# A change to a kernel

A Trainium2 kernel in raw Bass. Each change is traced through the code before it is run; then its result is given, and at the end why.

## The inputs

From the reference program:

~~~python
D_MODEL = 1024
BATCH = 1
SEQ = 512
DEPTH = 2
MIX_A = 512
MLSTM_HEADS = 4
MLSTM_DH = MIX_A // MLSTM_HEADS
MLSTM_CHUNK = 128
CONV_K = 4
MIX_B = D_MODEL - MIX_A
S5_GROUP = 16
S5_GROUPS = MIX_B // S5_GROUP
S5_STATE = 64
DT_MIN = 1e-3
DT_MAX = 1e-1
IN_A = 4 * MIX_A + 2 * MLSTM_HEADS + MIX_B
NSA_HEADS = 16
NSA_KV = 4
NSA_DH = D_MODEL // NSA_HEADS
KV_W = NSA_KV * NSA_DH
CMP_BLOCK = 32
CMP_STRIDE = 16
CMP_HIDDEN = 256
SEL_BLOCK = 64
SEL_TOPK = 16
WINDOW = 512
NSA_QBLOCK = 32
IN_C = D_MODEL + 6 * KV_W + 3 * NSA_HEADS
FORCE = 1e9
REL_BUCKETS = 32
REL_MAX_DIST = 128
MOE_GROUPS = 4
MOE_PER_GROUP = 4
MOE_EXPERTS = MOE_GROUPS * MOE_PER_GROUP
MOE_HIDDEN = 256
MOE_TOPK = 2
N_EVEN = (DEPTH + 1) // 2
N_ODD = DEPTH // 2
EPS = 1e-6
NEG = -1e30
kernel_name = 'hybrid_mlstm_s5_nsa_hmoe'
~~~

The reference program's inputs, by name, type and shape:

~~~text
x: float32 [1, 512, 1024]
c: float32 [1, 1024]
rel_bias: float32 [32, 16]
ada_w: float32 [2, 2, 1024, 3072]
ada_b: float32 [2, 2, 3072]
norm_g: float32 [2, 2, 1024]
final_g: float32 [1024]
a_w_in: float32 [1, 1024, 2568]
a_conv: float32 [1, 4, 1024]
a_b_i: float32 [1, 4]
a_b_f: float32 [1, 4]
a_head_g: float32 [1, 512]
s5_lam_re: float32 [1, 32, 64]
s5_lam_im: float32 [1, 32, 64]
s5_log_dt: float32 [1, 32]
s5_b_re: float32 [1, 32, 64, 16]
s5_b_im: float32 [1, 32, 64, 16]
s5_c_re: float32 [1, 32, 16, 64]
s5_c_im: float32 [1, 32, 16, 64]
s5_d: float32 [1, 32, 16]
s5_glu_w: float32 [1, 32, 16, 16]
s5_glu_b: float32 [1, 32, 16]
a_w_out: float32 [1, 1024, 1024]
n_w_in: float32 [1, 1024, 2608]
n_b_gate: float32 [1, 48]
n_cmp_pos: float32 [1, 2, 32, 64]
n_cmp_w1: float32 [1, 2, 2048, 256]
n_cmp_b1: float32 [1, 2, 256]
n_cmp_w2: float32 [1, 2, 256, 64]
n_cmp_b2: float32 [1, 2, 64]
n_w_out: float32 [1, 1024, 1024]
r_grp_w: float32 [2, 1024, 4]
r_grp_b: float32 [2, 4]
r_exp_w: float32 [2, 1024, 4, 4]
r_exp_b: float32 [2, 4, 4]
e_w_gate: float32 [2, 16, 1024, 256]
e_w_up: float32 [2, 16, 1024, 256]
e_w_down: float32 [2, 16, 256, 1024]
~~~

## The kernel

This version passes the check below. Parts that the changes do not touch are left out, as marked.

~~~python
from contextlib import ExitStack
import numpy as np
import concourse.bass as bass
from concourse import mybir
F32 = mybir.dt.float32
U32 = mybir.dt.uint32
ALU = mybir.AluOpType
ACT = mybir.ActivationFunctionType
AX = mybir.AxisListType
P = 128
T = 512
D = 1024
KD = D // P
# ... lines 14 to 16 left out
G5, S5P, S5C = 32, 64, 16
TAU = 8
NCH = T // TAU
NPW = TAU + 1
NH, NKV, R, DH = 16, 4, 4, 64
# ... lines 22 to 26 left out
EPS = 1e-6
# ... lines 28 to 33 left out
PB = 128
CC = 256
PI = float(np.pi)
C1 = 6.28125
# ... lines 38 to 45 stand in the diff
for _h in range(MH):
    STAGES += [("ml_h", 1 + NT + 2)] + [(f"ada1_{_h + 1}", 1)]
# ... lines 48 to 67 left out
for _n, (_, _i, _b) in enumerate(STEPS):
# ... lines 69 to 87 left out
def expert_chunks(l):
    out = []
# ... lines 90 to 96 stand in the diff
          + expert_chunks(0) + [("nin", 0, 0), ("nin", 0, 1)]
          + [x for c in range(8) for x in (("ada", 3, c), ("nin", 0, c + 2))]
# ... lines 99 to 101 left out
PLACE, LAST = {}, {}
# ... lines 103 to 122 left out
def dims(ap, *free, off=0):
    return bass.AP(tensor=ap.tensor, offset=ap.offset + off, ap=[list(ap.ap[0])] + [list(f) for f in free])
def build(nc, a, onehot, out):
# ... lines 126 to 128 left out
    with ExitStack() as ctx:
# ... lines 130 to 135 left out
        xT = sb("xT", [P, KD, T])
        hT = sb("hT", [P, KD, T])
        mixT = sb("mixT", [P, KD, T])
        arena = sb("arena", [P, 27136])
        ident = sb("ident", [P, P])
        ones = sb("ones", [P, P])
        par = sb("par", [P, 128 + 96])
        mod = sb("mod", [P, 4, 24])
        amul = sb("amul", [P, KD])
        sil = sb("sil", [P, KD])
        rstd = sb("rstd", [P, T])
        small = sb("small", [P, 96])
        def region(start, shape, parts=P, of=arena):
            n = int(np.prod(shape))
            ap = of[0:parts, start:start + n]
            if len(shape) == 1:
                return ap
            letters = "abcde"[:len(shape)]
            return ap.rearrange(f"p ({' '.join(letters)}) -> p {' '.join(letters)}",
                                **{x: s for x, s in zip(letters[1:], shape[1:])})
        Mt = region(0, [G5, P])
        ET = region(4096, [G5, P])
        Vaug = region(4096, [NT, MH, 129])
        F9 = region(8192, [G5, NPW, S5C])
        twc = region(12800, [G5, NCH])
        tws = region(14848, [G5, NCH])
        hmx = region(12800, [NT, MH, P])
        uk = region(16896, [G5, TAU, S5C])
        uk2 = region(16896, [TAU, MA], parts=NCH)
        Gk = region(16896, [G5, P], parts=16)
        ea = region(16896, [G5, NCH])
        za = region(18944, [G5, NCH])
# ... lines 168 to 170 left out
        Ba = region(20992, [G5, S5C])
        Bb = region(21504, [G5, S5C])
        Ca = region(22016, [G5, S5C])
        Cb = region(22528, [G5, S5C])
        Bba = region(23040, [G5, S5C])
        Bbb = region(23552, [G5, S5C])
        pc = region(24064, [G5, NPW])
        ps = region(24352, [G5, NPW])
        pt = region(24640, [G5, NPW])
        crow = region(25088, [2, 4, P])
        lrow = region(26112, [2, P], parts=32)
        s5s = region(26368, [16, G5])
        Ea = region(0, [G5, TAU, S5C], of=mixT[:, :, :].rearrange("p a b -> p (a b)"))
        so = region(0, [NT, MA], of=mixT[:, :, :].rearrange("p a b -> p (a b)"))
        F9f = region(8192, [G5, NPW * S5C])
# ... lines 186 to 214 left out
        Pw = region(20488, [4, T])
# ... lines 216 to 221 stand in the diff
        w2k = region(24968, [2, P])
# ... lines 223 to 226 left out
        tab = region(6144, [NH], parts=33)
# ... lines 228 to 232 left out
        frs = region(4096, [1024], parts=NH)
        osb = region(8192, [NT, D])
        wif = sb("wif", [P, KD, 8])
        gluc = region(7184, [G5, S5C])
        blk = region(7696, [TAU])
        vecs = sb("vecs", [P, 8])
        d5 = sb("d5", [16, G5])
        glub = sb("glub", [P, G5])
# ... lines 241 to 244 left out
        ct1 = region(2 * (T + 3), [T], of=misc)
# ... lines 246 to 249 left out
        sgn = sb("sgn", [P, 1])
        tokn = sb("tokn", [P, NT])
        jj = sb("jj", [P, P])
# ... lines 253 to 255 left out
        wsem = [sem(f"chunk_in{i}") for i in range(NSLOT + NXS)]
# ... lines 257 to 263 stand in the diff
                 "qk_ready", "v_ready", "so_ready", "arg_ready", "dexp_ready", "w_ready", "hm_ready",
                 "mixh_ready", "mix_ready", "x_upd", "dve_chain", "act_chain", "pool_chain", "dbg_out",
# ... lines 266 to 271 left out
        S = {n: sem(n) for n in names}
        xg_in = [sem(f"xg_in{i}") for i in range(4)]
        def bank(stage, i=0):
            return banks[TILE[(stage, i)][0]]
        def wait_full(eng, stage, i=0):
            b, nth = TILE[(stage, i)]
            eng.wait_ge(full[b], nth + 1)
        def wait_bank(eng, stage, i=0):
            b, nth = TILE[(stage, i)]
            if nth:
                eng.wait_ge(free[b], nth)
        def wait_read(eng, stage, i=0):
            b, nth = TILE[(stage, i)]
            eng.wait_ge(free[b], nth + 1)
        def fsem(stage, i=0):
            return full[TILE[(stage, i)][0]]
        def rsem(stage, i=0):
            return free[TILE[(stage, i)][0]]
        block = ctx.enter_context(nc.Block())
        def chunk(kind, m, c):
            s = PLACE[(kind, m, c)][0]
            return ring[:, s, :, :] if s < NSLOT else xring[s - NSLOT]
        @block.sync
        def _(sp):
# ... lines 296 to 320 left out
            for kind, m, c in CHUNKS:
                s, count, former = PLACE[(kind, m, c)]
                if s >= NSLOT and (m, s) not in in_arena:
                    in_arena.add((m, s))
                    sp.wait_ge(S["x_upd"], KD * (2 * m + 1))
                if former:
                    k0, m0, c0 = former
                    if k0 == "cw":
# ... lines 329 to 336 stand in the diff
                w = src[kind](m, c)
                if kind == "ed":
                    dst = dst.rearrange("p k c -> p (k c)").rearrange("p (k c) -> p k c", c=D)
                w = w.rearrange("(p k) c -> p k c" if kind in ("eg", "eu") else "(k p) c -> p k c", p=P)
                sp.dma_start(dst, w).then_inc(wsem[s], 16)
            for t in range(NT):
                sp.wait_ge(S["out_ready"], 2 * t + 2)
                sp.dma_start(out[0, t * P:(t + 1) * P, :], osb[:, t, :]).then_inc(S["out_sem"], 16)
            sp.wait_ge(S["out_sem"], 16 * NT)
        def wait_chunk(eng, kind, m, c):
            s, count, _ = PLACE[(kind, m, c)]
            eng.wait_ge(wsem[s], 16 * count)
# ... lines 349 to 352 left out
        def _(pe):
            mm, tr = nc.tensor.matmul, nc.tensor.transpose
            pe.wait_ge(S["const_ready"], 1)
            pe.wait_ge(S["x_in"], 16 * NT)
# ... lines 357 to 361 left out
            wait_bank(pe, "param")
            pe.wait_ge(S["raw_in"], RAW_IN)
            b = bank("param")
            tr(b[:, 0:128], raw[:, 0, :], ident[:, :])
# ... lines 366 to 371 stand in the diff
                    last = tr(bank("ct", s)[:, t * P:(t + 1) * P], crow[:, s, t, :], ident[:, :])
                last.then_inc(fsem("ct", s), 1)
            for i in range(2):
                wait_bank(pe, "fvec", i)
                if i == 0:
# ... lines 377 to 428 stand in the diff
                    for t in range(NT):
# ... lines 430 to 434 left out
            def ch_proj(stage, kind, m, cs, first=0):
                for n, c in enumerate(cs):
                    wait_chunk(pe, kind, m, c)
                    for j in range(2):
                        i = first + 2 * n + j
                        wait_bank(pe, stage, i)
                        for k in range(KD):
                            last = mm(bank(stage, i)[:, :], chunk(kind, m, c)[:, k, j * P:(j + 1) * P], hT[:, k, :],
                                      start=(k == 0), stop=(k == KD - 1))
# ... lines 444 to 449 stand in the diff
                for q in range(4):
                    last = tr(bank("u2", i)[0:NCH, q * P:(q + 1) * P],
                              dims(Ug[:, 8 * (i // 2), :], [TAU, NCH], off=4 * (i % 2) + q), ident[:, :])
                last.then_inc(fsem("u2", i), 1)
            for g in range(G5):
                if g % 8 == 0:
                    wait_bank(pe, "ut", g // 8)
                    pe.wait_ge(S["uk_ready"], 8)
                last = tr(bank("ut", g // 8)[:, (g % 8) * NCH:(g % 8 + 1) * NCH],
# ... lines 459 to 470 stand in the diff
                    wait_bank(pe, "s5_e1", g // 8)
                    pe.wait_ge(S["ug_ready"], 4)
                    pe.wait_ge(S["et_ready"], 8)
                last = mm(bank("s5_e1", g // 8)[:, (g % 8) * NCH:(g % 8 + 1) * NCH], ET[:, g, :], Ug[:, g, :],
                          start=True, stop=True)
                if g % 8 == 7:
                    last.then_inc(fsem("s5_e1", g // 8), 1)
            for i in range(4):
                wait_bank(pe, "s5_eb", i)
                pe.wait_ge(S["ea_ready"], i + 1)
                mm(bank("s5_eb", i)[:, :], perm[:, :], ea[:, 8 * i:8 * i + 8, :].rearrange("p a b -> p (a b)"),
                   start=True, stop=True).then_inc(fsem("s5_eb", i), 1)
# ... lines 483 to 511 left out
            for i in range(8):
                st, ii = ("s5_k", i) if i < 4 else ("s5_t", i - 4)
# ... lines 514 to 740 left out
            for n in range(NI + 3):
# ... lines 742 to 762 left out
                if n >= 3:
# ... lines 764 to 768 left out
                    if b == 0:
                        half = 128 * (hp % 2)
# ... lines 771 to 792 left out
        def _(act):
            AC = nc.scalar.activation
            cnt = [0]
            def link(ins):
                cnt[0] += 1
                ins.then_inc(S["act_chain"], 1)
                act.wait_ge(S["act_chain"], cnt[0])
# ... lines 800 to 807 left out
            act.wait_ge(S["const_ready"], 1)
            for s, r, ap in rows:
                d(raw[r:r + ap.shape[0], s, :], ap).then_inc(S["raw_in"], 16)
            for half in range(2):
# ... lines 812 to 860 stand in the diff
                AC(rstd[:, :], rstd[:, :], ACT.Sqrt).then_inc(S["sqrt_ready"], 1)
# ... lines 862 to 879 stand in the diff
            AC(grow[:, 2, :], grow[:, 2, :], ACT.Ln, bias=1.0).then_inc(S["act_gate"], 1)
            act.wait_ge(S["arg_ready"], 2)
            AC(grow[:, 1, :], grow[:, 1, :], ACT.Exp).then_inc(S["act_gate"], 1)
            def conv_tile(st, i, n):
                wait_full(act, st, i)
                if n >= 2:
                    act.wait_ge(S["conv_ready"], n - 1)
                AC(cpad[:, n % 2, 3:], bank(st, i)[:, :], ACT.Copy).then_inc(S["cpad_ready"], 1)
                act.wait_ge(S["cpad_ready"], n + 1)
                nc.scalar.nop().then_inc(rsem(st, i), 1)
            def conv_sig(n):
# ... lines 891 to 893 left out
                AC(ct1[:, :], qkT[:, n, :], ACT.Sigmoid).then_inc(S["sig_ready"], 1)
# ... lines 895 to 900 stand in the diff
                   ACT.Copy).then_inc(S["ea_ready"], 1)
                act.wait_ge(S["ea_ready"], i + 1)
                nc.scalar.nop().then_inc(rsem("s5_e1", i), 1)
            for n in range(4, 8):
                conv_tile("qk2", n - 4, n)
# ... lines 906 to 1079 left out
            for i in range(8):
                wait_full(act, "xo", i)
                AC(osb[:, i // 2, (i % 2) * T:(i % 2 + 1) * T], bank("xo", i)[:, :], ACT.Copy).then_inc(S["out_ready"], 1)
        @block.vector
        def _(dve):
            V = nc.vector
            cnt = [0]
            def link(ins):
                cnt[0] += 1
                ins.then_inc(S["dve_chain"], 1)
# ... lines 1090 to 1122 stand in the diff
                link(V.tensor_scalar(t, x, 1.0 / (2 * PI), MAGIC, ALU.mult, ALU.add))
                link(V.tensor_scalar(t, t, MAGIC, None, ALU.subtract))
                for part in (C1, C2, C3):
                    link(V.tensor_scalar(c, t, -part, None, ALU.mult))
                    link(V.tensor_tensor(x, x, c, ALU.add))
                link(V.tensor_scalar(x, x, 3.1415925, -3.1415925, ALU.min, ALU.max))
                link(V.tensor_scalar(c, x, -1.0, None, ALU.mult))
                link(V.tensor_tensor(c, x, c, ALU.max))
# ... lines 1131 to 1136 stand in the diff
            signal(S["dve_s5"])
            dve.wait_ge(S["act_s5"], 4)
# ... lines 1139 to 1155 left out
            link(V.tensor_tensor(t1, t1, t2, ALU.subtract))
# ... lines 1157 to 1168 stand in the diff
            bB = dims(Bbb[:, 0, :], [S5C, G5], [0, TAU], [1, S5C])
            t4 = Mt.rearrange("p g (t c) -> p g t c", t=TAU)
            link(V.tensor_tensor(Ea, pcr, bA, ALU.mult))
# ... lines 1172 to 1232 stand in the diff
            link(V.tensor_scalar(li, bank("gates", 0)[0:4, :], vecs[0:4, 0:1], None, ALU.add))
            signal(rsem("gates", 0))
            wait_full(dve, "gates", 1)
            link(V.tensor_scalar(lf, bank("gates", 1)[0:4, :], vecs[0:4, 1:2], None, ALU.add))
            signal(rsem("gates", 1))
# ... lines 1238 to 1243 stand in the diff
            link(V.tensor_tensor_scan(sc, nM, lf, 0.0, ALU.mult, ALU.add))
            link(V.tensor_tensor(A, li, sc, ALU.subtract))
# ... lines 1246 to 1270 left out
                link(V.tensor_tensor(f2(za[:, sl]), bank("s5_eb", i)[:, :], f2(tws[:, sl]), ALU.mult))
                signal(rsem("s5_eb", i))
# ... lines 1273 to 1291 left out
            dve.wait_ge(S["glu_in"], 16 * TAU)
            for i in range(4):
# ... lines 1294 to 1297 left out
                if i == 0:
                    ada_part(1, 0)
                wait_full(dve, "s5_glu", i)
# ... lines 1301 to 1307 stand in the diff
                sl = slice(8 * i, 8 * i + 8)
                link(V.tensor_tensor(f2(Ug[:, sl]), f2(za[:, sl]), f2(ea[:, sl]), ALU.mult))
                signal(S["ys_ready"])
            for i in range(8):
                st, ii = ("s5_k", i) if i < 4 else ("s5_t", i - 4)
                wait_full(dve, st, ii)
                link(V.tensor_copy(uk2[:, :, 64 * i:64 * i + 64].rearrange("p t (g c) -> p g t c", c=S5C),
                                   bank(st, ii)[0:NCH, :].rearrange("p (g t c) -> p g t c", t=TAU, c=S5C)))
                signal(rsem(st, ii))
# ... lines 1317 to 1655 left out
        def _(pool):
            G = nc.gpsimd
            cnt = [0]
            def link(ins):
                cnt[0] += 1
                ins.then_inc(S["pool_chain"], 1)
                pool.wait_ge(S["pool_chain"], cnt[0])
# ... lines 1663 to 1678 left out
            link(G.iota(tokn[:, :], pattern=[[P, NT]], base=-4096, channel_multiplier=1,
                        allow_small_or_imprecise_dtypes=True))
# ... lines 1681 to 1691 stand in the diff
            pool.wait_ge(S["st_ready"], 1)
# ... lines 1693 to 1700 left out
            pool.dma_start(headg[:, :], a["a_head_g"].rearrange("o g -> (o g)").partition_broadcast(P)).then_inc(S["headg_in"], 16)
# ... lines 1702 to 1747 left out
            pool.dma_start(b2v[:, :], a["n_cmp_b2"][0, 1].partition_broadcast(P)).then_inc(S["nsa_in"], 16)
            pool.dma_start(bng[:, :], a["n_b_gate"][0].partition_broadcast(P)).then_inc(S["nsa_in"], 16)
            pool.wait_ge(S["f_out"], 16)
            pool.wait_ge(S["x_upd"], 2 * KD)
            for p in range(0, P, REP):
                pool.dma_start(biasT[p:p + REP, :, :],
                               bass.AP(tensor=bias_d.tensor, offset=bias_d.offset + P - 1 - p,
                                       ap=[[1023, REP], [REP * 1024, NH], [1, T]])).then_inc(S["bias_in"], 16)
            ada_sums(3)
# ... lines 1757 to 1764 stand in the diff
    ratio = np.log(np.maximum(dist, 1).astype(np.float32) / np.float32(exact)) / np.float32(np.log(MAXD / exact))
# ... lines 1766 to 1768 left out
def kernel(**inputs):
# ... lines 1770 to 1778 left out
    onehot = nc.dram_tensor("in_onehot", [33, 1024], F32, kind="ExternalInput").ap()
# ... lines 1780 to 1783 left out
~~~

## The check

Each version is built for the chip and then run in the instruction-level simulator with its race detector on. The run must end, and the outputs must be finite and agree with the reference within bounds. A version can fail by a data race, a semaphore race, a deadlock, NaN or inf, wrong values, a read of memory that it has not written, or a refusal by the build. The simulator fills memory that was never written with NaN and refuses most reads of bytes that still belong to an earlier tile.

## Change 1, to the kernel above

~~~diff
--- before.py
+++ after.py
@@ -38,8 +38,9 @@
 C2 = float(np.float32(2 * np.pi - C1))
 C3 = float(2 * np.pi - C1 - C2)
 MAGIC = 12582912.0
-STAGES = [("x", KD), ("param", 1), ("ct", 2), ("fvec", 2), ("ada0", 1), ("s5_e", 8), ("s5_g", 8), ("norm0", 1),
-          ("u", 4), ("u2", 8), ("ut", 4), ("gates", 2), ("qk", 4), ("s5_e1", 4), ("s5_eb", 4), ("qk2", 4),
+STAGES = [("x", KD), ("param", 1), ("adap", 1), ("norm0", 1), ("adap", 1), ("ct", 2), ("fvec", 2), ("adap", 2), ("ada0", 1),
+          ("u", 4), ("adap", 2), ("ada0g", 1), ("gates", 2), ("s5_e", 8), ("u2", 8), ("ut", 4), ("s5_g", 8), ("qk", 4),
+          ("s5_e1", 4), ("s5_eb", 4), ("qk2", 4),
           ("s5_zb", 4), ("s5_y", 4), ("v", 8), ("ada1_0", 1), ("s5_glu", 4), ("o", 8), ("s5_k", 4), ("s5_t", 4),
           ("gcol", 1)]
 STAGES += [("ml_h", 4)]
@@ -90,7 +91,8 @@
     for e in range(NI2 + 1):
         out += [(w, l, e) for w in ("eg", "eu") if e < NI2] + [("ed", l, e - 1)] * (e > 0)
     return out
-CHUNKS = ([("ada", 0, c) for c in range(12)] + [("ain", 0, c) for c in (8, 9, 0, 1, 2, 3, 4, 5)]
+CHUNKS = ([("ada", 0, c) for c in range(8)] + [("ain", 0, 8), ("ain", 0, 9)] + [("ada", 0, c) for c in range(8, 12)]
+          + [("ain", 0, c) for c in (0, 1, 2, 3, 4, 5)]
           + [("ada", 1, 0), ("ada", 1, 1), ("ain", 0, 6), ("ain", 0, 7)] + [("ada", 1, c) for c in range(2, 12)]
           + [("aout", 0, 0), ("aout", 0, 1), ("ada", 2, 0), ("ada", 2, 1), ("aout", 0, 2), ("aout", 0, 3)]
           + [("ada", 2, c) for c in range(2, 12)]
@@ -216,6 +218,8 @@
         PTc = region(22536, [4, T])
         Pr = region(16384, [3, 2, T])
         PTr = region(19456, [3, 2, T])
+        arow = region(6160, [2, 2, CC])
+        silz = region(7184, [KD, 32])
         oh = region(5120, [1024], parts=33)
         chid = region(22536, [2, 2, NKV, 32])
         wng = region(24584, [KD, 48])
@@ -257,7 +261,7 @@
         ada_used = sem("ada_used")
         full = [sem(f"bank_full{i}") for i in range(8)]
         free = [sem(f"bank_free{i}") for i in range(8)]
-        names = ["x_in", "raw_in", "small_in", "const_ready", "x_ready", "par_ready", "sil_ready", "mod_ready",
+        names = ["x_in", "raw_in", "dt_in", "c_in", "small_in", "angle", "pool_s5", "twiddle", "rows_ready", "rows_used", "const_ready", "x_ready", "par_ready", "sil_ready", "mod_ready",
                  "pow_ready", "e_ready", "et_ready", "g_ready", "m_in", "sq_ready", "h_part", "h_ready",
                  "uk_ready", "ug_ready", "act_s5", "dve_s5", "ea_ready", "za_ready", "xs_ready", "y_ready",
                  "ys_ready", "glu_in", "glu_ready", "gates_ready", "gcol_ready", "cpad_ready", "conv_ready", "sig_ready",
@@ -329,8 +333,12 @@
                         sp.wait_ge(S["cw_used"], 2 * m0 + c0 + 1)
                     elif k0 == "ada" and m0 == 3:
                         sp.wait_ge(S["ada_sum"], 24 + c0 + 1)
+                    elif k0 == "ada" and m0:
+                        sp.wait_ge(ada_used, 6 + 12 * (m0 - 1) + c0 + 1)
+                    elif k0 == "ada" and c0 % 2:
+                        wait_full(sp, "adap", c0 // 2)
                     elif k0 == "ada":
-                        sp.wait_ge(ada_used, 12 * m0 + c0 + 1)
+                        sp.wait_ge(ada_used, c0 // 2 + 1)
                     else:
                         wait_full(sp, *LAST_TILE[(k0, m0, c0)])
                 dst = chunk(kind, m, c)
@@ -366,6 +374,50 @@
             tr(b[:, 128:224], raw[0:96, 1, :], ident[0:96, 0:96])
             tr(b[:, 224:256], lrow[:, 0, :], ident[0:32, 0:32])
             tr(b[:, 256:288], lrow[:, 1, :], ident[0:32, 0:32]).then_inc(fsem("param"), 1)
+            def ada_rows(q):
+                wait_bank(pe, "adap", q)
+                pe.wait_ge(S["sil_ready"], 1)
+                b = bank("adap", q)
+                for c in (2 * q, 2 * q + 1):
+                    wait_chunk(pe, "ada", 0, c)
+                    o = CC * (c % 2)
+                    for k in range(KD):
+                        g = k % 4
+                        last = mm(b[32 * g:32 * g + 32, o:o + CC], silz[:, k, :], chunk("ada", 0, c)[:, k, :],
+                                  start=(k < 4), stop=(k >= 4), skip_group_check=True)
+                    last.then_inc(fsem("adap", q) if c % 2 else ada_used, 1)
+            def ada_columns(q, stage):
+                if q in (0, 4):
+                    wait_bank(pe, stage)
+                pe.wait_ge(S["rows_ready"], q + 1)
+                for j in range(4):
+                    last = mm(bank(stage)[:, 4 * q + j:4 * q + j + 1], arow[:, q % 2, j // 2, P * (j % 2):P * (j % 2) + P],
+                              ones[:, 0:1], start=True, stop=True)
+                last.then_inc(fsem(stage) if q in (3, 5) else S["rows_used"], 1)
+            def ada(m, chunks, stage, i=0):
+                wait_bank(pe, stage, i)
+                pe.wait_ge(S["sil_ready"], 1)
+                for c in chunks:
+                    w = chunk("ada", m, c)
+                    pe.wait_ge(S["ada_sum"], 12 * (m - 1) + c + 1)
+                    for j in range(2):
+                        last = mm(bank(stage, i)[:, 2 * c + j:2 * c + j + 1], w[:, 0, j * P:(j + 1) * P],
+                                  ones[:, 0:1], start=True, stop=True)
+                    last.then_inc(ada_used, 1)
+                mm(bank(stage, i)[:, 32:33], ones[:, :], sil[:, 0:1], start=True, stop=True).then_inc(fsem(stage, i), 1)
+            def ada_part(m, q):
+                ada(m, (2 * q, 2 * q + 1), f"ada{m}_{q}")
+            def norm(m):
+                wait_bank(pe, f"norm{m}")
+                b = bank(f"norm{m}")
+                for k in range(KD):
+                    pe.wait_ge(S["sq_ready"], KD * m + k + 1)
+                    last = mm(b[:, :], ones[:, :], hT[:, k, :], start=(k == 0), stop=(k == KD - 1))
+                last.then_inc(fsem(f"norm{m}"), 1)
+            ada_rows(0)
+            norm(0)
+            ada_rows(1)
+            pe.wait_ge(S["c_in"], 16 * 4)
             for s in range(2):
                 wait_bank(pe, "ct", s)
                 for t in range(4):
@@ -377,52 +429,12 @@
                     pe.wait_ge(S["oh_in"], 32)
                 mm(bank("fvec", i)[0:NH, :], tab[:, :], oh[:, T * i:T * i + T], start=True,
                    stop=True).then_inc(fsem("fvec", i), 1)
-            def ada(m, chunks, stage, i=0):
-                wait_bank(pe, stage, i)
-                pe.wait_ge(S["sil_ready"], 1)
-                for c in chunks:
-                    w = chunk("ada", m, c)
-                    if m:
-                        pe.wait_ge(S["ada_sum"], 12 * (m - 1) + c + 1)
-                        for j in range(2):
-                            last = mm(bank(stage, i)[:, 2 * c + j:2 * c + j + 1], w[:, 0, j * P:(j + 1) * P],
-                                      ones[:, 0:1], start=True, stop=True)
-                        last.then_inc(ada_used, 1)
-                        continue
-                    wait_chunk(pe, "ada", m, c)
-                    for j in range(2):
-                        for k in range(KD):
-                            last = mm(bank(stage, i)[:, 2 * c + j:2 * c + j + 1], w[:, k, j * P:(j + 1) * P],
-                                      sil[:, k:k + 1], start=(k == 0), stop=(k == KD - 1))
-                    last.then_inc(ada_used, 1)
-                mm(bank(stage, i)[:, 32:33], ones[:, :], sil[:, 0:1], start=True, stop=True).then_inc(fsem(stage, i), 1)
-            def ada_part(m, q):
-                ada(m, (2 * q, 2 * q + 1), f"ada{m}_{q}")
-            def norm(m):
-                wait_bank(pe, f"norm{m}")
-                b = bank(f"norm{m}")
-                for k in range(KD):
-                    pe.wait_ge(S["sq_ready"], KD * m + k + 1)
-                    last = mm(b[:, :], ones[:, :], hT[:, k, :], start=(k == 0), stop=(k == KD - 1))
-                last.then_inc(fsem(f"norm{m}"), 1)
-            ada(0, range(12), "ada0")
-            for g in range(G5):
-                if g % 4 == 0:
-                    wait_bank(pe, "s5_e", g // 4)
-                    pe.wait_ge(S["e_ready"], 1)
-                last = tr(bank("s5_e", g // 4)[:, (g % 4) * P:(g % 4 + 1) * P],
-                          Ea[:, g].rearrange("p a b -> p (a b)"), ident[:, :])
-                if g % 4 == 3:
-                    last.then_inc(fsem("s5_e", g // 4), 1)
-            for g in range(G5):
-                if g % 4 == 0:
-                    wait_bank(pe, "s5_g", g // 4)
-                    pe.wait_ge(S["pow_ready"], 1)
-                last = mm(bank("s5_g", g // 4)[0:16, (g % 4) * P:(g % 4 + 1) * P], Bba[:, g, :],
-                          F9f[:, g, 0:P], start=True, stop=True)
-                if g % 4 == 3:
-                    last.then_inc(fsem("s5_g", g // 4), 1)
-            norm(0)
+            ada_rows(2)
+            ada_columns(0, "ada0")
+            ada_columns(1, "ada0")
+            ada_rows(3)
+            ada_columns(2, "ada0")
+            ada_columns(3, "ada0")
             def tok_proj(stage, kind, m, cs, lhs, nwait=False):
                 for n, c in enumerate(cs):
                     wait_chunk(pe, kind, m, c)
@@ -444,6 +456,24 @@
                         last.then_inc(fsem(stage, i), 1)
             pe.wait_ge(S["h_ready"], KD)
             ch_proj("u", "ain", 0, (8, 9))
+            ada_rows(4)
+            ada_rows(5)
+            ada_columns(4, "ada0g")
+            ada_columns(5, "ada0g")
+            for s in range(2):
+                wait_bank(pe, "gates", s)
+                for k in range(KD):
+                    last = mm(bank("gates", s)[0:4, :], wif[:, k, 4 * s:4 * s + 4], hT[:, k, :],
+                              start=(k == 0), stop=(k == KD - 1))
+                last.then_inc(fsem("gates", s), 1)
+            for g in range(G5):
+                if g % 4 == 0:
+                    wait_bank(pe, "s5_e", g // 4)
+                    pe.wait_ge(S["e_ready"], 1)
+                last = tr(bank("s5_e", g // 4)[:, (g % 4) * P:(g % 4 + 1) * P],
+                          Ea[:, g].rearrange("p a b -> p (a b)"), ident[:, :])
+                if g % 4 == 3:
+                    last.then_inc(fsem("s5_e", g // 4), 1)
             for i in range(8):
                 wait_bank(pe, "u2", i)
                 pe.wait_ge(S["ut_ready"], 4)
@@ -459,12 +489,14 @@
                           uk[0:NCH, g].rearrange("p a b -> p (a b)"), ident[0:NCH, 0:NCH])
                 if g % 8 == 7:
                     last.then_inc(fsem("ut", g // 8), 1)
-            for s in range(2):
-                wait_bank(pe, "gates", s)
-                for k in range(KD):
-                    last = mm(bank("gates", s)[0:4, :], wif[:, k, 4 * s:4 * s + 4], hT[:, k, :],
-                              start=(k == 0), stop=(k == KD - 1))
-                last.then_inc(fsem("gates", s), 1)
+            for g in range(G5):
+                if g % 4 == 0:
+                    wait_bank(pe, "s5_g", g // 4)
+                    pe.wait_ge(S["pow_ready"], 1)
+                last = mm(bank("s5_g", g // 4)[0:16, (g % 4) * P:(g % 4 + 1) * P], Bba[:, g, :],
+                          F9f[:, g, 0:P], start=True, stop=True)
+                if g % 4 == 3:
+                    last.then_inc(fsem("s5_g", g // 4), 1)
             ch_proj("qk", "ain", 0, (0, 1))
             for g in range(G5):
                 if g % 8 == 0:
@@ -812,49 +844,43 @@
                 d(raw[84:85, 1, 64 * half:64 * half + 64], a["n_cmp_b2"][0, 0:1, :]).then_inc(S["raw_in"], 16)
                 for s, key in enumerate(("s5_lam_re", "s5_lam_im")):
                     d(lrow[:, s, 64 * half:64 * half + 64], a[key][0]).then_inc(S["raw_in"], 16)
-                for s in range(2):
-                    key = ("s5_c_re", "s5_c_im")[(half + s) % 2]
-                    d(crow[:, s, :, 64 * half:64 * half + 64],
-                      a[key][0].rearrange("(t g) c p -> (g c) t p", g=8)).then_inc(S["raw_in"], 16)
-            assert RAW_IN == 16 * (7 + 2 * 5)
-            for half in range(2):
-                for s, dst in enumerate((Ba, Bb)):
-                    key = ("s5_b_re", "s5_b_im")[(half + s) % 2]
-                    d(dst[64 * half:64 * half + 64], a[key][0].rearrange("g p c -> p g c")).then_inc(S["small_in"], 16)
-            d(s5s[:, 0, :], a["s5_log_dt"].rearrange("o g -> (o g)").partition_broadcast(P)).then_inc(S["small_in"], 16)
-            d(wif[:, :, :], a["a_w_in"][0, :, 2048:2056].rearrange("(k p) c -> p k c", p=P)).then_inc(S["small_in"], 16)
-            d(d5[:, :], a["s5_d"][0].rearrange("g c -> c g"), allow_slow_non_contiguous=True).then_inc(S["small_in"], 16)
-            d(vecs[0:4, 0:1], a["a_b_i"].rearrange("o h -> h o")).then_inc(S["small_in"], 16)
-            d(vecs[0:4, 1:2], a["a_b_f"].rearrange("o h -> h o")).then_inc(S["small_in"], 16)
-            for tau in range(TAU):
-                d(glub[16 * tau:16 * tau + 16, :], a["s5_glu_b"][0].rearrange("g c -> c g"),
-                  allow_slow_non_contiguous=True).then_inc(S["small_in"], 16)
-            assert SMALL_IN == 16 * (4 + 5 + TAU)
+            assert RAW_IN == 16 * (7 + 2 * 3)
             for j in range(KD):
                 wait_full(act, "x", j)
                 AC(xT[:, j, :], bank("x", j)[:, :], ACT.Copy).then_inc(rsem("x", j), 1)
             nc.scalar.nop().then_inc(S["x_ready"], 1)
             act.wait_ge(S["par_ready"], 1)
             AC(small[:, 0:KD], par[:, PB:PB + 8], ACT.Sigmoid).then_inc(S["act_gate"], 1)
-            act.wait_ge(S["small_in"], SMALL_IN)
+            for k in range(KD):
+                wait_read(act, "x", k)
+                AC(hT[:, k, :], xT[:, k, :], ACT.Square).then_inc(S["sq_ready"], 1)
+            act.wait_ge(S["dt_in"], 16)
             AC(s5s[:, 1, :], s5s[:, 0, :], ACT.Exp).then_inc(S["act_s5"], 1)
+            def ada_row(q):
+                wait_full(act, "adap", q)
+                if q == 5:
+                    wait_full(act, "ada0")
+                elif q >= 2:
+                    act.wait_ge(S["rows_used"], q - 1)
+                AC(arow[:, q % 2].rearrange("p a b -> p (a b)"), bank("adap", q)[:, :], ACT.Copy).then_inc(S["rows_ready"], 1)
+                act.wait_ge(S["rows_ready"], q + 1)
+                nc.scalar.nop().then_inc(rsem("adap", q), 1)
             act.wait_ge(S["dve_s5"], 1)
             AC(ps[:, :, :], pc[:, :, :], ACT.Exp).then_inc(S["act_s5"], 1)
+            ada_row(0)
+            act.wait_ge(S["var_ready"], 1)
+            AC(rstd[:, :], rstd[:, :], ACT.Sqrt).then_inc(S["sqrt_ready"], 1)
+            ada_row(1)
             act.wait_ge(S["dve_s5"], 2)
             AC(F9[:, :, :, 0], F9[:, :, :, 0], ACT.Sin).then_inc(S["act_s5"], 1)
             AC(F9[:, :, :, 1], F9[:, :, :, 1], ACT.Sin).then_inc(S["act_s5"], 1)
-            act.wait_ge(S["dve_s5"], 3)
-            AC(tws[:, :, :], tws[:, :, :], ACT.Sin).then_inc(S["act_s5"], 1)
-            AC(twc[:, :, :], twc[:, :, :], ACT.Sin).then_inc(S["act_s5"], 1)
-            act.wait_ge(S["f_out"], 16)
-            for i in range(8):
-                wait_full(act, "s5_e", i)
-                AC(ET[:, 4 * i:4 * i + 4, :].rearrange("p a b -> p (a b)"), bank("s5_e", i)[:, :],
-                   ACT.Copy).then_inc(rsem("s5_e", i), 1)
-            nc.scalar.nop().then_inc(S["et_ready"], 8)
+            ada_row(2)
+            ada_row(3)
+            for k in range(KD):
+                act.wait_ge(S["h_part"], k + 1)
+                AC(hT[:, k, :], hT[:, k, :], ACT.Identity, bias=mod[:, 0, k:k + 1]).then_inc(S["h_ready"], 1)
             def norm(m):
-                if m:
-                    act.wait_ge(S["x_upd"], KD * m)
+                act.wait_ge(S["x_upd"], KD * m)
                 for k in range(KD):
                     AC(hT[:, k, :], xT[:, k, :], ACT.Square).then_inc(S["sq_ready"], 1)
                 act.wait_ge(S["var_ready"], m + 1)
@@ -862,18 +888,32 @@
                 for k in range(KD if m < 4 else 0):
                     act.wait_ge(S["h_part"], KD * m + k + 1)
                     AC(hT[:, k, :], hT[:, k, :], ACT.Identity, bias=mod[:, m, k:k + 1]).then_inc(S["h_ready"], 1)
-            norm(0)
             for i in range(4):
                 wait_full(act, "u", i)
+                if i == 0:
+                    wait_full(act, "ct", 1)
+                    act.wait_ge(S["angle"], 2)
                 AC(Ug[:, 8 * i:8 * i + 8, :].rearrange("p a b -> p (a b)"), bank("u", i)[:, :],
                    ACT.Copy).then_inc(S["ut_ready"], 1)
                 act.wait_ge(S["ut_ready"], i + 1)
                 nc.scalar.nop().then_inc(rsem("u", i), 1)
+            ada_row(4)
+            ada_row(5)
+            act.wait_ge(S["f_out"], 16)
+            wait_full(act, "ada0g")
+            for i in range(8):
+                wait_full(act, "s5_e", i)
+                AC(ET[:, 4 * i:4 * i + 4, :].rearrange("p a b -> p (a b)"), bank("s5_e", i)[:, :],
+                   ACT.Copy).then_inc(rsem("s5_e", i), 1)
+            nc.scalar.nop().then_inc(S["et_ready"], 8)
             for i in range(4):
                 wait_full(act, "ut", i)
                 AC(Ug[:, 8 * i:8 * i + 8, :].rearrange("p a b -> p (a b)"), bank("ut", i)[:, :],
                    ACT.Copy).then_inc(rsem("ut", i), 1)
             nc.scalar.nop().then_inc(S["ug_ready"], 4)
+            act.wait_ge(S["twiddle"], 1)
+            AC(tws[:, :, :], tws[:, :, :], ACT.Sin).then_inc(S["act_s5"], 1)
+            AC(twc[:, :, :], twc[:, :, :], ACT.Sin).then_inc(S["act_s5"], 1)
             act.wait_ge(S["arg_ready"], 1)
             AC(grow[:, 2, :], grow[:, 2, :], ACT.Exp).then_inc(S["act_gate"], 1)
             act.wait_ge(S["act_gate"], 2)
@@ -895,6 +935,7 @@
             for n in range(4):
                 conv_tile("qk", n, n)
                 conv_sig(n)
+            act.wait_ge(S["m_in"], 16 * TAU)
             for i in range(4):
                 wait_full(act, "s5_e1", i)
                 AC(ea[:, 8 * i:8 * i + 8, :].rearrange("p a b -> p (a b)"), bank("s5_e1", i)[:, :],
@@ -1090,33 +1131,53 @@
                 dve.wait_ge(S["dve_chain"], cnt[0])
             def signal(s, n=1):
                 V.nop().then_inc(s, n)
+            def ada_out(m, lo, n, stage, i=0):
+                wait_full(dve, stage, i)
+                link(V.tensor_tensor(mod[:, m, lo:lo + n], bank(stage, i)[:, lo:lo + n], par[:, 24 * m + lo:24 * m + lo + n], ALU.add))
+                signal(rsem(stage, i))
+            def ada_part(m, q):
+                ada_out(m, 4 * q, 4, f"ada{m}_{q}")
+            def variance(m):
+                st = f"norm{m}"
+                wait_full(dve, st)
+                link(V.tensor_scalar(rstd[:, :], bank(st)[:, :], 1.0 / D, EPS, ALU.mult, ALU.add))
+                signal(rsem(st))
+                signal(S["var_ready"])
+            def normalize(m):
+                if m == 0:
+                    dve.wait_ge(S["x_ready"], 1)
+                if m == 0:
+                    ada_out(0, 0, 16, "ada0")
+                if m == 4:
+                    link(V.tensor_copy(amul[:, :], par[:, PB + 40:PB + 48]))
+                else:
+                    link(V.scalar_tensor_tensor(out=amul[:, :], in0=mod[:, m, 8:16], scalar=1.0,
+                                                in1=par[:, PB + 8 + 8 * m:PB + 16 + 8 * m], op0=ALU.add, op1=ALU.mult))
+                dve.wait_ge(S["sqrt_ready"], m + 1)
+                link(V.reciprocal(rstd[:, :], rstd[:, :]))
+                for k in range(KD):
+                    V.scalar_tensor_tensor(out=hT[:, k, :], in0=xT[:, k, :], scalar=amul[:, k:k + 1],
+                                           in1=rstd[:, :], op0=ALU.mult, op1=ALU.mult).then_inc(S["h_part"], 1)
+            def norm(m):
+                variance(m)
+                normalize(m)
             wait_full(dve, "param")
             link(V.tensor_copy(par[:, :], bank("param")[:, 0:224]))
             lre, lim = s5s[:, 2, :], s5s[:, 3, :]
             link(V.tensor_copy(s5s[:, 2:4, :].rearrange("p a b -> p (a b)"), bank("param")[:, 224:288]))
             V.nop().then_inc(rsem("param"), 1)
             signal(S["par_ready"])
-            wait_full(dve, "ct", 0)
-            dve.wait_ge(S["const_ready"], 1)
-            link(V.tensor_scalar(Ca.rearrange("p a b -> p (a b)"), bank("ct", 0)[:, :], sgn[:, 0:1], None, ALU.mult))
-            signal(rsem("ct", 0))
-            wait_full(dve, "ct", 1)
-            link(V.tensor_scalar(Cb.rearrange("p a b -> p (a b)"), bank("ct", 1)[:, :], -1.0, None, ALU.mult))
-            signal(rsem("ct", 1))
+            link(V.memset(silz.rearrange("p a b -> p (a b)"), 0.0))
             dve.wait_ge(S["act_gate"], 1)
+            link(V.tensor_tensor(silz[:, :, 0], small[:, 0:KD], par[:, PB:PB + 8], ALU.mult))
             link(V.tensor_tensor(sil[:, :], small[:, 0:KD], par[:, PB:PB + 8], ALU.mult))
             signal(S["sil_ready"])
-            for i in range(2):
-                wait_full(dve, "fvec", i)
-                link(V.tensor_copy(frs[:, T * (1 - i):T * (1 - i) + T], dims(bank("fvec", i)[0:NH, :], [-1, T], off=T - 1)))
-                signal(rsem("fvec", i))
-            signal(S["f_ready"])
-            dve.wait_ge(S["small_in"], SMALL_IN)
-            link(V.tensor_scalar(Bb[0:64].rearrange("p a b -> p (a b)"), Bb[0:64].rearrange("p a b -> p (a b)"), -1.0, None, ALU.mult))
+            dve.wait_ge(S["const_ready"], 1)
             dve.wait_ge(S["act_s5"], 1)
             are, ang = s5s[:, 4, :], s5s[:, 5, :]
             link(V.tensor_tensor(are, lre, s5s[:, 1, :], ALU.mult))
             link(V.tensor_tensor(ang, lim, s5s[:, 1, :], ALU.mult))
+            signal(S["angle"])
             def outer(o, x, n):
                 link(V.tensor_tensor(o, dims(x, [1, G5], [0, n]), dims(jj[:, :], [0, G5], [1, n]), ALU.mult))
             def reduce_angle(x, t, c):
@@ -1131,6 +1192,7 @@
                 link(V.tensor_scalar(c, c, -1.0, PI / 2, ALU.mult, ALU.add))
             outer(pc[:, :, :], are, NPW)
             signal(S["dve_s5"])
+            variance(0)
             sx, cx = F9[:, :, :, 0], F9[:, :, :, 1]
             outer(sx, ang, NPW)
             reduce_angle(sx, pt[:, :, :], cx)
@@ -1157,12 +1219,26 @@
             link(V.tensor_tensor(ki, t1, iv, ALU.mult))
             krb, kib = dims(kr, [1, G5], [0, S5C]), dims(ki, [1, G5], [0, S5C])
             tmp = Ea[:, :, 0, :]
+            dve.wait_ge(S["small_in"], SMALL_IN)
+            link(V.tensor_scalar(Bb[0:64].rearrange("p a b -> p (a b)"), Bb[0:64].rearrange("p a b -> p (a b)"), -1.0, None, ALU.mult))
             link(V.tensor_tensor(Bba, Ba, krb, ALU.mult))
             link(V.tensor_tensor(tmp, Bb, kib, ALU.mult))
             link(V.tensor_tensor(Bba, Bba, tmp, ALU.add))
             link(V.tensor_tensor(Bbb, Bb, krb, ALU.mult))
             link(V.tensor_tensor(tmp, Ba, kib, ALU.mult))
             link(V.tensor_tensor(Bbb, Bbb, tmp, ALU.subtract))
+            wait_full(dve, "ct", 0)
+            link(V.tensor_scalar(Ca.rearrange("p a b -> p (a b)"), bank("ct", 0)[:, :], sgn[:, 0:1], None, ALU.mult))
+            signal(rsem("ct", 0))
+            wait_full(dve, "ct", 1)
+            link(V.tensor_scalar(Cb.rearrange("p a b -> p (a b)"), bank("ct", 1)[:, :], -1.0, None, ALU.mult))
+            signal(rsem("ct", 1))
+            for i in range(2):
+                wait_full(dve, "fvec", i)
+                link(V.tensor_copy(frs[:, T * (1 - i):T * (1 - i) + T], dims(bank("fvec", i)[0:NH, :], [-1, T], off=T - 1)))
+                signal(rsem("fvec", i))
+            signal(S["f_ready"])
+            normalize(0)
             pcr = dims(pc[:, 0, :], [NPW, G5], [-1, TAU], [0, S5C], off=TAU - 1)
             psr = dims(ps[:, 0, :], [NPW, G5], [-1, TAU], [0, S5C], off=TAU - 1)
             bA = dims(Bba[:, 0, :], [S5C, G5], [0, TAU], [1, S5C])
@@ -1172,61 +1248,17 @@
             link(V.tensor_tensor(t4, psr, bB, ALU.mult))
             link(V.tensor_tensor(Ea, Ea, t4, ALU.add))
             signal(S["e_ready"])
-            cA = dims(Ca[:, 0, :], [S5C, G5], [0, NPW], [1, S5C])
-            cB = dims(Cb[:, 0, :], [S5C, G5], [0, NPW], [1, S5C])
-            pcf = dims(pc[:, 0, :], [NPW, G5], [1, NPW], [0, S5C])
-            psf = dims(ps[:, 0, :], [NPW, G5], [1, NPW], [0, S5C])
-            tf = region(12800, [G5, NPW, S5C])
-            link(V.tensor_tensor(F9, pcf, cA, ALU.mult))
-            link(V.tensor_tensor(tf, psf, cB, ALU.mult))
-            link(V.tensor_tensor(F9, F9, tf, ALU.add))
+            tf = region(0, [G5 // 2, NPW, S5C])
+            for g in (0, G5 // 2):
+                cA = dims(Ca[:, g, :], [S5C, G5 // 2], [0, NPW], [1, S5C])
+                cB = dims(Cb[:, g, :], [S5C, G5 // 2], [0, NPW], [1, S5C])
+                pcf = dims(pc[:, g, :], [NPW, G5 // 2], [1, NPW], [0, S5C])
+                psf = dims(ps[:, g, :], [NPW, G5 // 2], [1, NPW], [0, S5C])
+                link(V.tensor_tensor(F9[:, g:g + G5 // 2], pcf, cA, ALU.mult))
+                link(V.tensor_tensor(tf, psf, cB, ALU.mult))
+                link(V.tensor_tensor(F9[:, g:g + G5 // 2], F9[:, g:g + G5 // 2], tf, ALU.add))
             signal(S["pow_ready"])
-            link(V.tensor_scalar(ang, ang, float(TAU), None, ALU.mult))
-            outer(tws, ang, NCH)
-            reduce_angle(tws, za, twc)
-            signal(S["dve_s5"])
-            def ada_out(m, lo, n, stage, i=0):
-                wait_full(dve, stage, i)
-                link(V.tensor_tensor(mod[:, m, lo:lo + n], bank(stage, i)[:, lo:lo + n], par[:, 24 * m + lo:24 * m + lo + n], ALU.add))
-                signal(rsem(stage, i))
-            def ada_part(m, q):
-                ada_out(m, 4 * q, 4, f"ada{m}_{q}")
-            ada_out(0, 0, 24, "ada0")
-            link(V.memset(Mt, 0.0))
-            for i in range(8):
-                wait_full(dve, "s5_g", i)
-                link(V.tensor_copy(Gk[:, 4 * i:4 * i + 4, :].rearrange("p a b -> p (a b)"), bank("s5_g", i)[0:16, :]))
-                signal(rsem("s5_g", i))
-            dd = ct1[0:16, :].rearrange("p (g c) -> p g c", g=G5)
-            link(V.tensor_tensor(dd, dims(ident[0:16, :], [0, G5], [1, S5C]), dims(d5[:, :], [1, G5], [0, S5C]), ALU.mult))
-            link(V.tensor_tensor(Gk[:, :, 0:S5C], Gk[:, :, 0:S5C], dd, ALU.add))
-            signal(S["g_ready"])
-            def norm(m):
-                if m == 4:
-                    link(V.tensor_copy(amul[:, :], par[:, PB + 40:PB + 48]))
-                else:
-                    link(V.scalar_tensor_tensor(out=amul[:, :], in0=mod[:, m, 8:16], scalar=1.0,
-                                                in1=par[:, PB + 8 + 8 * m:PB + 16 + 8 * m], op0=ALU.add, op1=ALU.mult))
-                st = f"norm{m}"
-                wait_full(dve, st)
-                link(V.tensor_scalar(rstd[:, :], bank(st)[:, :], 1.0 / D, EPS, ALU.mult, ALU.add))
-                signal(rsem(st))
-                signal(S["var_ready"])
-                dve.wait_ge(S["sqrt_ready"], m + 1)
-                link(V.reciprocal(rstd[:, :], rstd[:, :]))
-                for k in range(KD):
-                    V.scalar_tensor_tensor(out=hT[:, k, :], in0=xT[:, k, :], scalar=amul[:, k:k + 1],
-                                           in1=rstd[:, :], op0=ALU.mult, op1=ALU.mult).then_inc(S["h_part"], 1)
-            dve.wait_ge(S["x_ready"], 1)
-            norm(0)
-            dve.wait_ge(S["m_in"], 16 * TAU)
-            for n in range(8):
-                wait_full(dve, "u2", n)
-                g0, q = 8 * (n // 2), 4 * (n % 2)
-                link(V.tensor_copy(uk[0:NCH, g0:g0 + 8, q:q + 4, :],
-                                   bank("u2", n)[0:NCH, :].rearrange("p (t g c) -> p g t c", t=4, c=S5C)))
-                signal(rsem("u2", n))
-                signal(S["uk_ready"])
+            ada_out(0, 16, 8, "ada0g")
             wait_full(dve, "gates", 0)
             li, lf, sc = (grow[:, i, :] for i in range(3))
             A, E5, nM = li, lf, rstd[0:MH, :]
@@ -1238,6 +1270,26 @@
             link(V.tensor_scalar(sc, lf, -1.0, None, ALU.mult))
             link(V.tensor_tensor(sc, lf, sc, ALU.min))
             signal(S["arg_ready"])
+            dve.wait_ge(S["pool_s5"], 1)
+            for n in range(8):
+                wait_full(dve, "u2", n)
+                g0, q = 8 * (n // 2), 4 * (n % 2)
+                link(V.tensor_copy(uk[0:NCH, g0:g0 + 8, q:q + 4, :],
+                                   bank("u2", n)[0:NCH, :].rearrange("p (t g c) -> p g t c", t=4, c=S5C)))
+                signal(rsem("u2", n))
+                signal(S["uk_ready"])
+            link(V.scalar_tensor_tensor(out=twc, in0=tws, scalar=-1.0, in1=tws, op0=ALU.mult, op1=ALU.max))
+            link(V.tensor_scalar(twc, twc, -1.0, PI / 2, ALU.mult, ALU.add))
+            signal(S["twiddle"])
+            wait_full(dve, "ut", 3)
+            for i in range(8):
+                wait_full(dve, "s5_g", i)
+                link(V.tensor_copy(Gk[:, 4 * i:4 * i + 4, :].rearrange("p a b -> p (a b)"), bank("s5_g", i)[0:16, :]))
+                signal(rsem("s5_g", i))
+            dd = ct1[0:16, :].rearrange("p (g c) -> p g c", g=G5)
+            link(V.tensor_tensor(dd, dims(ident[0:16, :], [0, G5], [1, S5C]), dims(d5[:, :], [1, G5], [0, S5C]), ALU.mult))
+            link(V.tensor_tensor(Gk[:, :, 0:S5C], Gk[:, :, 0:S5C], dd, ALU.add))
+            signal(S["g_ready"])
             dve.wait_ge(S["act_gate"], 3)
             link(V.scalar_tensor_tensor(out=lf, in0=lf, scalar=0.0, in1=sc, op0=ALU.min, op1=ALU.subtract))
             link(V.memset(nM, 1.0))
@@ -1301,7 +1353,7 @@
                 for g in range(8 * i, 8 * i + 8):
                     V.tensor_scalar(ea[:, g, :], bank("s5_glu", i)[:, (g % 8) * NCH:(g % 8 + 1) * NCH],
                                     glub[:, g:g + 1], None, ALU.add).then_inc(S["dve_s5"], 1)
-                dve.wait_ge(S["dve_s5"], 3 + 8 * i + 8)
+                dve.wait_ge(S["dve_s5"], 2 + 8 * i + 8)
                 signal(rsem("s5_glu", i))
                 signal(S["rs_ready"])
                 dve.wait_ge(S["act_s5"], 6 + i + 1)
@@ -1681,11 +1733,43 @@
             link(G.iota(jj[:, :], pattern=[[1, P]], base=0, channel_multiplier=0,
                         allow_small_or_imprecise_dtypes=True))
             G.nop().then_inc(S["const_ready"], 1)
+            d = pool.dma_start
+            d(s5s[:, 0, :], a["s5_log_dt"].rearrange("o g -> (o g)").partition_broadcast(P)).then_inc(S["dt_in"], 16)
+            for half in range(2):
+                for s in range(2):
+                    key = ("s5_c_re", "s5_c_im")[(half + s) % 2]
+                    d(crow[:, s, :, 64 * half:64 * half + 64],
+                      a[key][0].rearrange("(t g) c p -> (g c) t p", g=8)).then_inc(S["c_in"], 16)
+            for half in range(2):
+                for s, dst in enumerate((Ba, Bb)):
+                    key = ("s5_b_re", "s5_b_im")[(half + s) % 2]
+                    d(dst[64 * half:64 * half + 64], a[key][0].rearrange("g p c -> p g c")).then_inc(S["small_in"], 16)
             link(G.memset(tab[32:33, :], NEG))
-            pool.dma_start(tab[0:32, :], a["rel_bias"]).then_inc(S["oh_in"], 16)
-            pool.dma_start(oh[:, :], onehot).then_inc(S["oh_in"], 16)
+            d(tab[0:32, :], a["rel_bias"]).then_inc(S["oh_in"], 16)
+            d(oh[:, :], onehot).then_inc(S["oh_in"], 16)
+            d(wif[:, :, :], a["a_w_in"][0, :, 2048:2056].rearrange("(k p) c -> p k c", p=P)).then_inc(S["small_in"], 16)
+            d(d5[:, :], a["s5_d"][0].rearrange("g c -> c g"), allow_slow_non_contiguous=True).then_inc(S["small_in"], 16)
+            d(vecs[0:4, 0:1], a["a_b_i"].rearrange("o h -> h o")).then_inc(S["small_in"], 16)
+            d(vecs[0:4, 1:2], a["a_b_f"].rearrange("o h -> h o")).then_inc(S["small_in"], 16)
+            for tau in range(TAU):
+                d(glub[16 * tau:16 * tau + 16, :], a["s5_glu_b"][0].rearrange("g c -> c g"),
+                  allow_slow_non_contiguous=True).then_inc(S["small_in"], 16)
+            assert SMALL_IN == 16 * (4 + 4 + TAU)
+            pool.wait_ge(S["angle"], 1)
+            link(G.tensor_scalar(s5s[:, 13, :], s5s[:, 5, :], float(TAU), None, ALU.mult))
+            link(G.tensor_tensor(tws, dims(s5s[:, 13, :], [1, G5], [0, NCH]), dims(jj[:, :], [0, G5], [1, NCH]), ALU.mult))
+            G.nop().then_inc(S["angle"], 1)
+            link(G.tensor_scalar(za, tws, 1.0 / (2 * PI), MAGIC, ALU.mult, ALU.add))
+            link(G.tensor_scalar(za, za, MAGIC, None, ALU.subtract))
+            for part in (C1, C2, C3):
+                link(G.tensor_scalar(twc, za, -part, None, ALU.mult))
+                link(G.tensor_tensor(tws, tws, twc, ALU.add))
+            link(G.tensor_scalar(tws, tws, 3.1415925, -3.1415925, ALU.min, ALU.max))
+            G.nop().then_inc(S["pool_s5"], 1)
             pool.wait_ge(S["f_ready"], 1)
             pool.dma_start(bias_d, dims(frs[:, 0:1], [0, REP], [1, 1024])).then_inc(S["f_out"], 16)
+            pool.wait_ge(S["pow_ready"], 1)
+            link(G.memset(Mt.rearrange("p a b -> p (a b)"), 0.0))
             pool.wait_ge(S["g_ready"], 1)
             for tau in range(TAU):
                 pool.dma_start(Mt[16 * tau:16 * tau + 16, :, 16 * tau:P], Gk[:, :, 0:P - 16 * tau]).then_inc(S["m_in"], 16)
@@ -1757,8 +1841,8 @@
             wait_full(pool, "ao", NH // 2 - 1)
             gathers(1)
 NSA_IN = 16 * 6
-RAW_IN = 16 * 17
-SMALL_IN = 16 * 17
+RAW_IN = 16 * 13
+SMALL_IN = 16 * 16
 def bucket_rows():
     dist = np.arange(2 * T) - T
     exact = BUCKETS // 2
~~~

### Trace

1. Hunks in order.
   - STAGES: six `adap` tiles, `ada0`, `ada0g`; gates, `s5_e`, `s5_g` move.
   - CHUNKS: `ain` 8, 9 come between `ada` 7 and 8.
   - Regions: `arow` 6160..7184, `silz` 7184..7440.
   - Seven new semaphores: `dt_in`, `c_in`, `angle`, `pool_s5`, `twiddle`, `rows_ready`, `rows_used`.
   - SP: new slot-release waits for `ada`.
   - PE: `ada_rows`, `ada_columns`, a new order.
   - ACT: loads leave; squares, row copies and table work are reordered.
   - DVE: `variance`/`normalize` are split, `tf` moves, twiddle reduction leaves.
   - Pool: gains the loads, the twiddle angles and the `Mt` memset.
   - Counts: `RAW_IN` 13, `SMALL_IN` 16, `dve_s5` base 3 to 2.

2. Row matmul arithmetic. For c=0 the outputs are `b[32*g:32*g+32, 0:256]`, with k=0..3 starting quadrants 0..3 and k=4..7 adding. Does the second chunk's `start` destroy the first half? The Trainium skill's PSUM page says a first matmul clears bits, not data, over the bank and written quadrants. Chunk c=0 is complete by then, so its 256 columns stay. Quadrants are independent, and the four interleaved groups sit in four of them. All 128 rows and 512 columns are written before `ada_row` copies the bank.

3. Column matmul. `silz` holds sil in column 0 and zeros elsewhere, so rows 0, 32, 64, 96 hold partial sums and the rest hold 0. `arow` slice [128,128] against `ones[:, 0:1]` sums partitions into column 4q+j. For q=3 these are 12..15; for q=5, 20..23. That matches 2c+j. `ada_out(0, 0, 16, "ada0")` and `ada_out(0, 16, 8, "ada0g")` read exactly the written columns. Output starts 0/32/64/96 are the legal column tiles.

4. `arow` double buffer. `rows_used` is raised by q=0,1,2,4. ACT row 2 waits 1 (column q=0), row 3 waits 2, row 4 waits 3 (column q=2), row 5 waits `ada0` full (column q=3). Each overwritten buffer's reader is covered. PE waits `rows_ready` q+1.

5. SP releases. Even c raises `ada_used` (six in all), odd c raises the `adap` bank. A former (0,6) waits 4, given by c=0,2,4,6; a former (0,7) waits `adap` 3. For m0=1, c0=0 the wait is 7, after six; m0=2, c0=11 waits 30, the total after m=2. Chunk order agrees with PE: 0..7, `ain` 8, 9, then 8..11. The PLACE code is left out.

6. Repeated `adap` entries in STAGES: do indices continue? The TILE code is left out, but the printed `ml_h` entries already repeat. With eight banks taken in turn (an assumption): adap2 bank 0, adap3 1, ada0 2, u 3..6, adap4 7, adap5 0, ada0g 1, gates 2, 3, `s5_e` from 4.

7. Deadlock under that placement. `ada0` needs norm0 freed by `variance(0)`, which DVE runs after `dve_s5` 1 and before any `ada0` wait. u needs adap1, ct0, ct1, fvec0, all released before `normalize(0)` ends. The last two `s5_e` tiles need gates, which DVE reads after `ada0g`, and PE has issued both already. `s5_g` needs u2 and ut freed; DVE waits `ut` 3 full before reading `s5_g`, and PE issues ut first. ACT's `f_out` wait needs `f_ready`, which precedes `normalize(0)`, and Pool reaches that DMA after only `angle`. Pool's `dt_in` DMA precedes its `angle` wait. No cycle appears.

8. Norm 0. Squares wait `wait_read(act, "x", k)` after xT copies. DVE overwrites `hT` only after norm0 is full, so PE's reads are over. `rstd` passes DVE, `var_ready`, ACT sqrt, `sqrt_ready`, DVE reciprocal. `x_ready` rides on a nop, which is not a completion signal; but `sqrt_ready` follows ACT's waits on every x copy, so the DVE reads are ordered.

9. Ug written early: does it kill live data? Its definition is left out. Its use as `Ug[:, g, :]` for 64 output columns makes it 32×64 = 2048 words. The added waits, `ct` 1 full and `angle` 2, name crow and s5s, consistent with 25088..27136. Under that placement lrow was read in param, crow by ct, and s5s by DVE before `normalize(0)` and by Pool before `angle` 2. `Bba`, `pc`, `ps` end at 24640 and stay alive for Ea and F9.

10. ET at 4096..8192 covers frs, oh, tab, arow and silz. The evacuation waits `f_out` and `ada0g` full, which follows fvec and the last row and column matmuls. Closed. The loader of gluc, also at 7184, is left out.

11. Twiddle. Pool writes tws, twc, za and raises `pool_s5`. `uk` 16896..20992 overlaps za; DVE has `dve.wait_ge(S["pool_s5"], 1)` before that copy. `twc` becomes π/2−|tws|, then `twiddle`, then both ACT sines: `act_s5` 5 and 6, as before. s5s row 13 as scratch depends on DVE lines left out; no printed line touches it.

12. `tf` at 0..2304 overlaps t4, whose last reader is linked. Pool clears Mt after `pow_ready`, linked, then waits `g_ready` for its DMAs. `Gk` overlaps uk, and `wait_full(dve, "ut", 3)` closes that. `ea` overlaps Gk, so the moved wait `act.wait_ge(S["m_in"], 16 * TAU)` precedes ea; za follows through `s5_eb`.

13. Removed waits. PE gates read `wif` with no `small_in` wait; h_ready comes from h_part, after DVE's `small_in` wait. ET readers: u2 waits on the `s5_e` banks being freed on copy completion, ahead of `s5_e1`. Ug likewise through `s5_g` 4..7 under the same placement. `dd` in ct1 comes before DVE's part of conv; the matching wait in `conv_sig` is left out.

14. Counts. `RAW_IN`: 17 minus 4 crow loads is 13. `SMALL_IN`: 17 minus log_dt is 16, and 4+4+8 agrees. `c_in` is 4×16. `dve_s5` now has two early signals, so 2+8i+8 is right. Pool's moved loads touch SBUF only, and its arithmetic has no PSUM operand.

15. No fault was followed to a failure. The riskiest new accesses are the early Ug write, closed by the `ct` 1 and `angle` 2 waits, and Gk over uk, closed by the `ut` 3 wait. What remains is unseen: row 13, and TILE. The forecast is a pass.

Verdict before the run: it passes the check (chance of passing: 77 in 100).

### Result

The version passed the check. It also gave the right result on a Trainium2 chip.

## Why change 1 passed

A near version failed with a data race:

~~~text
RaceCondition: Single-core race (core 0)
READ(xT) without proper synchronization with prior op WRITE(xT) which is Activation instruction #15, but this READ is only synchronized with Activation instructions through #14.
Prior Instruction I-6614 : ACT Activation wait:S[bank_full1]>=1 out=[dt.float32@xT_set+512:[[4096, 128], [1, 512]]] in=[dt.float32@bank1_set:[[512, 128], [1, 512]], 0, 1, 0] func=ActivationFunctionType.Copy  update:S[bank_free1]++1
Current Instruction I-6631 : ACT Activation out=[dt.float32@hT_set+512:[[4096, 128], [1, 512]]] in=[dt.float32@xT_set+512:[[4096, 128], [1, 512]], 0, 1, 0] func=ActivationFunctionType.Square  update:S[sq_ready]++1
~~~

From that version to this one (the hunks that bear on the fault; 10 others are left out):

~~~diff
--- before.py
+++ after.py
@@ -852,4 +853,5 @@
             AC(small[:, 0:KD], par[:, PB:PB + 8], ACT.Sigmoid).then_inc(S["act_gate"], 1)
             for k in range(KD):
+                wait_read(act, "x", k)
                 AC(hT[:, k, :], xT[:, k, :], ACT.Square).then_inc(S["sq_ready"], 1)
             act.wait_ge(S["dt_in"], 16)
~~~

The easiest break was the moved squares. Before the change, ACT squared `xT` only inside `norm(0)`, after `wait_full(act, "s5_e", i)`. If tiles take the eight banks in turn (TILE is left out), those `s5_e` tiles stood behind the freeing of every `x` bank. Now ACT squares almost directly after its own copies.

The line that holds it is `wait_read(act, "x", k)`. It waits until `free` of that tile's bank reaches nth + 1, and that increment rides on the copy itself.

The near version lacked this line. Its message names the pair: I-6614, a Copy into `xT_set+512` that raises `bank_free1`, and I-6631, a Square reading `xT_set+512` with no wait. That offset is block 1. Order was known only through Activation instruction #14, likely block 0's copy, reached through `par_ready` if `param` reuses bank 0.

The rule comes from the message: an earlier place on ACT's queue does not order the read after the write. The Trainium skill's VectorE page agrees, treating a same-engine read-after-write as needing a semaphore. The `x_ready` nop would not have helped, because its PSUM page says a nop's increment is not a completion signal. The near version on a chip: not run.

The trace in hindsight. Step 8 decided it: it named `wait_read(act, "x", k)`, and also why `sqrt_ready` covers DVE's reads of `xT` where the `x_ready` nop does not. Step 15 ranked other accesses as riskier.

Two false wordings, neither deciding. Step 7, "after only `angle`": Pool also waits on its own `pool_chain` after each link, and on `f_ready` right before the DMA. Step 11, "no printed line touches it": two new Pool lines write and read `s5s[:, 13, :]`.

The other counts hold: `RAW_IN` 13, `SMALL_IN` 16, `ada_used` 7 and 30, `tf` 2304.

Steps 6, 7 and 13 assumed banks in turn, and step 9 inferred where `Ug` lies. The pass shows no deadlock and no flagged race there; it does not confirm those placements.

To carry over. When a change moves an ACT read close behind the ACT instruction that writes the same SBUF bytes, look for a wait that implies the writing instruction's completion, such as one on a semaphore that it raises itself, or an explicit drain; queue order, or the increment of a nop with no such wait or drain before it, does not order the pair.
